# A change to a kernel

A Trainium2 kernel in raw Bass. Each change is traced through the code before it is run; then its result is given, and at the end why.

## The inputs

From the reference program:

~~~python
D_MODEL = 1024
BATCH = 1
SEQ = 512
DEPTH = 1
DEC_BATCH = 8
DEC_SEQ = 4
PAST_LEN = 4096
PAGE_SIZE = 128
MIX_WIDTH = D_MODEL
HGRN_WIDTH = MIX_WIDTH // 2
HGRN_HEADS = 4
HGRN_HEAD_DIM = HGRN_WIDTH // HGRN_HEADS
HGRN_KEY_DIM = 128
HGRN_KEY_WIDTH = HGRN_HEADS * HGRN_KEY_DIM
CONV_DIM = MIX_WIDTH - HGRN_WIDTH
CONV_GROUPS = 8
CONV_K = 3
IN_SIZES = [HGRN_KEY_WIDTH, HGRN_KEY_WIDTH, HGRN_WIDTH, HGRN_WIDTH,
            CONV_DIM, CONV_DIM, CONV_DIM]
N_IN = sum(IN_SIZES)
N_EXPERTS = 16
N_EXPERT_GROUPS = 4
EXPERTS_PER_GROUP = N_EXPERTS // N_EXPERT_GROUPS
TOP_K = 2
EXPERT_FF = 512
CHUNK = 64
ALPHA = (2 * DEPTH) ** 0.25
BETA = (8 * DEPTH) ** -0.25
LN_EPS = 1e-5
RMS_EPS = 1e-6
kernel_name = "hgrn2_shortconv_parallel_moe_decoder_step"
_drawn_inputs = setup_inputs
def setup_inputs(seed: int = 0) -> dict:
    key = jax.random.key(seed)
    ks = jax.random.split(key, 20)
    nrm = jax.random.normal
    f32 = jnp.float32
    return {
        "x_prompt": nrm(ks[0], (BATCH, SEQ, D_MODEL), f32),
        "x_sample": nrm(ks[1], (DEC_BATCH, DEC_SEQ, D_MODEL), f32),
        "state_hgrn": 0.5 * nrm(ks[2], (DEPTH, DEC_BATCH, HGRN_HEADS, HGRN_KEY_DIM, HGRN_HEAD_DIM), f32),
        "state_conv": nrm(ks[3], (DEPTH, DEC_BATCH, CONV_K - 1, CONV_DIM), f32),
        "w_in": nrm(ks[4], (DEPTH, D_MODEL, N_IN), f32) * D_MODEL ** -0.5,
        "w_out": nrm(ks[5], (DEPTH, MIX_WIDTH, D_MODEL), f32) * (MIX_WIDTH ** -0.5 * BETA),
        "lower_bounds": nrm(ks[6], (DEPTH, HGRN_KEY_WIDTH), f32),
        "hgrn_norm_g": 1.0 + 0.02 * nrm(ks[7], (DEPTH, HGRN_WIDTH), f32),
        "conv_w": nrm(ks[8], (DEPTH, CONV_K, CONV_DIM), f32) * CONV_K ** -0.5,
        "conv_norm_g": 1.0 + 0.02 * nrm(ks[9], (DEPTH, CONV_DIM), f32),
        "ln1_g": 1.0 + 0.02 * nrm(ks[10], (DEPTH, D_MODEL), f32),
        "ln1_b": 0.02 * nrm(ks[11], (DEPTH, D_MODEL), f32),
        "ln2_g": 1.0 + 0.02 * nrm(ks[12], (DEPTH, D_MODEL), f32),
        "ln2_b": 0.02 * nrm(ks[13], (DEPTH, D_MODEL), f32),
        "w_router": nrm(ks[14], (D_MODEL, N_EXPERTS), f32) * D_MODEL ** -0.5,
        "router_bias": 0.01 * nrm(ks[15], (N_EXPERTS,), f32),
        "w_gate": nrm(ks[16], (DEPTH, N_EXPERTS, D_MODEL, EXPERT_FF), f32) * D_MODEL ** -0.5,
        "w_up": nrm(ks[17], (DEPTH, N_EXPERTS, D_MODEL, EXPERT_FF), f32) * D_MODEL ** -0.5,
        "w_down": nrm(ks[18], (DEPTH, N_EXPERTS, EXPERT_FF, D_MODEL), f32) * (EXPERT_FF ** -0.5 * BETA),
    }
def setup_inputs(seed=0):
    import zlib
    import numpy as np
    out = dict(_drawn_inputs(seed))
    spreads = {}
    factors = {'ln2_g': 8.329, 'ln2_b': 7.927, 'router_bias': 3.388, 'hgrn_norm_g': 4.1}
    for name, (base, spread) in spreads.items():
        noise = np.random.default_rng([zlib.crc32(name.encode()), seed]).standard_normal(out[name].shape)
        drawn = base * np.exp(spread * noise) if base else spread * noise
        out[name] = __import__('jax').numpy.asarray(drawn.astype(out[name].dtype))
    for name, factor in factors.items():
        out[name] = (out[name] * factor).astype(out[name].dtype)
    return out
~~~

## The kernel

This version passes the check below. Parts that the changes do not touch are left out, as marked.

~~~python
from contextlib import ExitStack
import numpy as np
import concourse.bass as bass
from concourse import mybir
F32 = mybir.dt.float32
F32R = mybir.dt.float32r
U8 = mybir.dt.uint8
I32 = mybir.dt.int32
BF16 = mybir.dt.bfloat16
U32 = mybir.dt.uint32
ALU = mybir.AluOpType
ACT = mybir.ActivationFunctionType
AX = mybir.AxisListType.X
P = 128
D = 1024
KT = D // P
SEQ, DB, DS = 512, 8, 4
NS = DB * DS
T = SEQ + NS
HT = T // 2
NTT = (T + P - 1) // P
H = 4
# ... lines 23 to 28 left out
NWO = D // CW
# ... lines 30 to 33 left out
NOV = 8
NBLK = E + NOV
# ... lines 36 to 49 left out
C_ID, C_TRI, C_ONE, C_SEL, C_RST, C_SM = 0, 128, 256, 384, 416, 416 + T
C_QM = C_SM + 90
C_IO = C_QM + DB * NS
C_N = C_IO + P
SM_E16, SM_G4, SM_VAL, SM_SEQ, SM_TOK, SM_BLK = 0, 16, 20, 25, 33, 38
def constants():
# ... lines 56 to 62 left out
    t = np.arange(T)
    c[:, C_RST:C_RST + T] = np.where(t < SEQ, t % P != 0, (t - SEQ) % DS != 0)
    s = c[:, C_SM:]
    s[:, SM_E16:SM_E16 + E] = E - np.arange(E)
    s[:, SM_BLK:SM_BLK + NBLK + 1] = P * np.arange(NBLK + 1)
    s[:, SM_TOK:SM_TOK + NTT] = np.arange(NTT)[None, :] * P + p[:, None]
    c[:, C_IO:C_IO + P] = np.arange(P)[None, :]
    s[:, SM_G4:SM_G4 + TOPG] = TOPG - np.arange(TOPG)
    s[:, SM_VAL:SM_VAL + NTT] = (np.arange(NTT)[None, :] * P + p[:, None]) < T
# ... lines 72 to 79 left out
def build(nc, a):
    ctx = ExitStack()
    def sem(name):
        return ctx.enter_context(nc.semaphore(name))
    with ctx:
        x1_dram = nc.dram_tensor("x1_by_token", (T, D), F32, kind="Internal").ap()
        yg_dram = nc.dram_tensor("y_by_slot", (NBLK * P, D), F32, kind="Internal").ap()
        FW = 35472
        FA = ctx.enter_context(nc.sbuf_tensor("FA", [P, FW], F32))
# ... lines 89 to 91 left out
        ids = ctx.enter_context(nc.sbuf_tensor("ids", [P, NBLK], I32))
        slot_i = ctx.enter_context(nc.sbuf_tensor("slot_i", [P, 2 * NTT], I32))
        bank = [ctx.enter_context(nc.psum_tensor(f"bank{i}", [P, 512], F32)) for i in range(8)]
        def fa(off, n):
            return FA[:, off:off + n]
        const = fa(0, C_N)
        ident, tri = const[:, C_ID:C_ID + P], const[:, C_TRI:C_TRI + P]
        ones = const[:, C_ONE:C_ONE + P]
        groups = const[:, C_SEL:C_SEL + 32].rearrange("p (j g) -> p j g", j=4)
        reset = const[:, C_RST:C_RST + T]
        groups_t = const[0:8, C_RST:C_RST + 4 * P].rearrange("p (j c) -> p j c", j=4)
        small = const[:, C_SM:C_SM + 90]
# ... lines 104 to 111 left out
        raw += [fa(68 * K, 2048), fa(68 * K + 2 * H * T, 2048)]
        s0 = fa(32 * K, 4096).rearrange("p (b h v) -> p b h v", b=DB, h=H)
        A0 = 48 * K
        xn = fa(A0, NTT * D).rearrange("p (t n) -> p t n", t=NTT)
# ... lines 116 to 118 left out
        heads = lambda off: fa(off, H * T).rearrange("p (h t) -> p h t", h=H)
        q, k, b = heads(Q0), heads(Q0 + H * T), heads(Q0 + 2 * H * T)
        Z0 = Q0 + 3 * H * T
        z = heads(Z0)
        yc = heads(Z0)
        E0 = Z0 + H * T
        ex = [heads(E0), heads(E0 + H * T)]
        AT0 = E0 + 2 * H * T
        att = fa(AT0, H * NC * P).rearrange("p (h c t) -> p h c t", h=H, c=NC)
        att_s = fa(AT0 + H * NC * P, H * NS).rearrange("p (h t) -> p h t", h=H)
        U0 = AT0 + H * NC * P + H * NS
# ... lines 130 to 135 left out
        k_tok = fa(E0 + H * T, H * NC * P).rearrange("p (h c k) -> p h c k", h=H, c=NC)
        state = fa(E0, NC * H * P).rearrange("p (c h v) -> p c h v", c=NC, h=H)
        k_tok_s = fa(Q0 + H * T, 512).rearrange("p (h k) -> p h k", h=H)
        v_msk = fa(Q0 + H * T + 512, DB * P).rearrange("p (b v) -> p b v", b=DB)
        h_gain = fa(Q0 + H * T + 1536, 512)
        B0 = Q0 + 2 * H * T
# ... lines 142 to 144 left out
        r_conv = fa(B0 + 1024, T)[0:8, :]
        xr = fa(E0, NTT * D).rearrange("p (t n) -> p t n", t=NTT)
        ln = fa(Q0, 4 * D).rearrange("p (i n) -> p i n", i=4)
        x1T = [fa(U0, 2 * D).rearrange("p (k t) -> p k t", k=KT),
               fa(B0, 2 * D).rearrange("p (k t) -> p k t", k=KT),
# ... lines 150 to 153 left out
        off_blk = fa(B0 + 1024, 2 * NTT * NBLK).rearrange("p (s b) -> p s b", s=2 * NTT)
        in_blk = half(B0 + 1536, 2 * 2 * NTT * NBLK).rearrange("p (s i b) -> p s i b", s=2 * NTT, i=2)
        H0 = Z0 + 1024 + KT * NS
        tri_h, ones_h, iota_h, choice = half(H0, P), half(H0 + 64, P), half(H0 + 128, P), half(H0 + 192, NTT * E + E)
        row = half(H0 + 256, 2 * NTT)
# ... lines 159 to 164 stand in the diff
            fa(28 * K, NTT * D).rearrange("p (t n) -> p t n", t=NTT)
        split = [[RA[:, (8 * (2 * s + w)) * K:(8 * (2 * s + w) + 8) * K] for w in range(2)] for s in range(3)]
        xT = [RA[:, 32 * K + w * KT * T:32 * K + (w + 1) * KT * T].rearrange("p (k t) -> p k t", k=KT)
              for w in range(2)]
        xgT = [[RA[:, (48 + 8 * par + 4 * w) * K:(52 + 8 * par + 4 * w) * K].rearrange("p (k t) -> p k t", k=KT)
# ... lines 170 to 196 left out
                                                       sem("o_transposed"), sem("o_hi"), sem("o_lo"))
        s_xr, s_lnp, s_lnp2, s_wr = sem("residual_in"), sem("ln1_params_in"), sem("ln2_params_in"), sem("router_in")
        s_xr0 = sem("residual_zeroed")
        s_w, s_wc = sem("mix_out"), sem("mix_added")
        s_var, s_std, s_xgn, s_x1 = sem("ln_var"), sem("ln_std"), sem("ln_scaled"), sem("ln_out")
# ... lines 202 to 207 stand in the diff
        m_xg = [sem(f"moe_x_in{i}") for i in range(2)]
        m_t, m_th, m_tl = sem("moe_x_transposed"), sem("moe_xT_hi"), sem("moe_xT_lo")
        m_hi, m_lo, m_use = sem("moe_hi"), sem("moe_lo"), sem("moe_chunk_used")
        m_sg, m_h, m_ht, m_hh, m_hl = sem("moe_silu"), sem("moe_h"), sem("moe_h_transposed"), sem("moe_hT_hi"), sem("moe_hT_lo")
        m_ya, m_yd = sem("moe_y_act"), sem("moe_y_dve")
# ... lines 213 to 250 left out
        def tok(tt):
            return slice(tt * P, min((tt + 1) * P, T))
# ... lines 253 to 279 left out
        def gate_count(bi):
            return 2 if isinstance(bi, int) and bi == 0 else 6 * bi + 0
        def up_count(bi):
            return 4 if isinstance(bi, int) and bi == 0 else 6 * bi + 4
        def down_count(bi):
            if isinstance(bi, int) and bi == E - 1:
# ... lines 286 to 289 left out
        def count_of(bi, j):
            if isinstance(bi, int) and bi == 0:
                return {0: 1, 1: 2, 4: 3, 5: 4}[j]
            if isinstance(bi, int) and bi == E:
                return 6 * E - 2 + j - 1
            return 6 * bi + j - 1
        def slot_free_count(bi, j):
            if isinstance(bi, int) and bi == 0:
                return 1 if j == 5 else None
            if isinstance(bi, int) and bi == 1 and j < 3:
                return 2 + j
            if isinstance(bi, int) and bi == E:
# ... lines 302 to 305 left out
        def used_count(bi, j):
            if isinstance(bi, int) and bi == 0:
                return {0: 1, 1: 2, 4: 3, 5: 4}[j]
            if isinstance(bi, int) and bi == E:
                return 6 * E - 2 + j - 1
            return 6 * bi + j - 1
        def split_slot(bi, j):
            if isinstance(bi, int) and bi == 0:
                return {0: 2, 1: 0, 4: 1, 5: 2}[j]
            if isinstance(bi, int) and bi == E:
# ... lines 316 to 318 left out
        def _(sp):
            sp.dma_start(const[:, C_ID:C_ID + P], a["const_f32"][:, C_ID:C_ID + P]).then_inc(s_id, 16)
# ... lines 321 to 339 left out
            sp.dma_start(const[:, C_TRI:C_N], a["const_f32"][:, C_TRI:C_N]).then_inc(s_const, 16)
# ... lines 341 to 356 left out
            sp.dma_start(h_gain, a["hgrn_norm_g"].broadcast_to([P, 512])).then_inc(s_hg, 16)
# ... lines 358 to 362 left out
            sp.dma_start(xr[:, 0:4, :], a["x_prompt"][0].rearrange("(t p) n -> p t n", p=P)).then_inc(s_xr, 16)
            sp.dma_start(xr[0:NS, 4, :], a["x_sample"].rearrange("b t n -> (b t) n")).then_inc(s_xr, 16)
            for i, name in enumerate(("ln1_g", "ln1_b")):
                sp.dma_start(ln[:, i, :], a[name].broadcast_to([P, D])).then_inc(s_lnp, 16)
            sp.wait_ge(s_cl, 4)
            sp.dma_start(wr, a["w_router"].rearrange("(k p) e -> p k e", p=P)).then_inc(s_wr, 16)
            sp.dma_start(rt[:, 448:464], a["router_bias"].unsqueeze(0).broadcast_to([P, E])).then_inc(s_wr, 16)
            sp.wait_ge(s_s0n, 2 * H)
            sp.dma_start(a["out_hgrn_sample"][0].rearrange("b h k v -> k b h v"), s0).then_inc(s_sto, 16)
            for i, name in ((2, "ln2_g"), (3, "ln2_b")):
                sp.dma_start(ln[:, i, :], a[name].broadcast_to([P, D])).then_inc(s_lnp2, 16)
            w_gu = [a["w_gate"][0], a["w_up"][0]]
            def gu_src(which, e, c):
                w = w_gu[which][e] if isinstance(e, int) else w_gu[which][bass.ds(e, 1)].squeeze(0)
                return w[c * 512:(c + 1) * 512, :].rearrange("(p t) n -> p (t n)", t=4)
            def d_src(e, c):
                w = a["w_down"][0][e] if isinstance(e, int) else a["w_down"][0][bass.ds(e, 1)].squeeze(0)
# ... lines 380 to 398 left out
            load(2, source(4, 0, None))
            sp.wait_ge(s_on, NTT)
            for tt in range(NTT):
                sp.wait_ge(s_x1, tt + 1)
                rows = P if tt < 4 else NS
                sp.dma_start(x1_dram[tt * P:tt * P + rows, :], xr[0:rows, tt, :]).then_inc(s_x1s, 16)
            load(6, source(2, 1, 0))
            moe_loads(1, 1, (4, 5))
            moe_loads(2, 2, (0,))
            sp.wait_ge(m_t, 1)
            load(7, source(3, 1, 0))
            moe_loads(2, 2, range(1, 6))
            with sp.Fori(0, (E - 4) // RING) as i:
                for s in range(3, 3 + RING):
                    moe_loads(RING * i + s, s)
            moe_loads(E - 1, E - 1)
            moe_loads(E, E, (2, 3))
            sp.wait_ge(s_slot, 3)
            n_over = sp.value_load(itab[0:1, 0:1], min_val=0, max_val=NOV)
# ... lines 418 to 426 left out
            for tt in range(NTT):
# ... lines 428 to 431 left out
                if tt < 4:
                    sp.dma_start(a["out_prompt"][0, tt * P:(tt + 1) * P, :], xr[:, tt, :]).then_inc(s_out, 16)
                else:
                    sp.dma_start(a["out_sample"].rearrange("b t n -> (b t) n"), xr[0:NS, tt, :]).then_inc(s_out, 16)
# ... lines 436 to 440 left out
        def _(pool):
            nc.gpsimd.memset(fa(32 * K, D), 0.0).then_inc(s_zero, 1)
            pool.wait_ge(s_zero, 1)
            pool.wait_ge(s_xl, 2 * NTT)
            fill_src = fa(32 * K, D).unsqueeze(1).broadcast_to([P, NOV, D])
            pool.wait_ge(s_lo, 2)
            pool.dma_start(yg_dram[E * P:NBLK * P, :].rearrange("(b p) n -> p b n", p=P), fill_src).then_inc(s_fill, 16)
            def exponents(l):
                L, n = 1 << l, T if l < SLEVELS else SEQ
# ... lines 450 to 453 left out
                mb = mid.broadcast_to(list(bl.shape))
# ... lines 455 to 460 left out
            for (c0, c1, w) in ((0, SEQ, P), (SEQ, T, DS)):
                bv = b[:, :, c0:c1].rearrange("p h (c t) -> p h c t", t=w)
                dv = ex[0][:, :, c0:c1].rearrange("p h (c t) -> p h c t", t=w)
                last = nc.gpsimd.tensor_tensor(dv, bv[:, :, :, w - 1:w].broadcast_to(list(bv.shape)), bv, ALU.subtract)
# ... lines 465 to 467 left out
            seq_cols = const[:, C_QM:C_QM + DB * NS].rearrange("p (b t) -> p b t", b=DB)
            for h in range(H):
                last = nc.gpsimd.tensor_tensor(q_msk[:, h], q[:, h, SEQ:T].unsqueeze(1).broadcast_to([P, DB, NS]), seq_cols, ALU.mult)
            last.then_inc(s_qm, 1)
            pool.wait_ge(s_hg, 16)
            for o in (NCH - 2, NCH - 1):
                half = slice((o % 2) * CW, (o % 2) * CW + CW)
                pool.wait_ge(s_eva, act_tiles.index(tiles_of(o)[-1]) + 1)
                nc.gpsimd.tensor_tensor(sg[:, 0:4, half], sg[:, 0:4, half],
                                        h_gain[:, half].unsqueeze(1).broadcast_to([P, 4, CW]), ALU.mult)
                nc.gpsimd.tensor_tensor(sg[0:NS, 4, half], sg[0:NS, 4, half], h_gain[0:NS, half], ALU.mult).then_inc(s_sg, 1)
            seq_mask = small[0:NS, SM_SEQ:SM_SEQ + DB].unsqueeze(2).broadcast_to([NS, DB, P])
            def mask_values(h):
                nc.gpsimd.tensor_tensor(v_msk[0:NS], v_tok[0:NS, 4, h * P:(h + 1) * P].unsqueeze(1).broadcast_to([NS, DB, P]),
# ... lines 482 to 485 left out
            nc.gpsimd.memset(xr[:, 4, :], 0.0).then_inc(s_xr0, 1)
            for h in range(1, H):
                pool.wait_ge(s_sus, 2 * h)
                mask_values(h)
            def gather(bi, par):
                pool.indirect_dma_start(
                    out=xg[par], out_offset=None, in_=x1_dram,
# ... lines 493 to 501 stand in the diff
                pool.wait_ge(m_ya, bi + 1)
                pool.wait_ge(m_yd, bi + 1)
                pool.dma_start(y_slot[bi], ysb[par]).then_inc(m_st[par], 16)
            def step(bi, par):
                pool.wait_ge(m_t, bi)
                if bi < E - 1:
                    gather(bi + 1, 1 - par)
# ... lines 509 to 517 left out
            with pool.If(0 < n_over):
                for v in range(NOV):
                    with pool.If(v < n_over):
                        pool.wait_ge(m_t, E + v)
                        gather(E + v, v % 2)
# ... lines 523 to 530 left out
            for tt in range(NTT - 1):
                pool.wait_ge(s_fs, tt + 1)
                nc.gpsimd.tensor_tensor(xr[:, tt, :], xr[:, tt, :], ln[:, 3, :], ALU.add).then_inc(s_yp, 1)
# ... lines 534 to 536 left out
        def _(act):
            chain = [0]
            def link(ins):
                chain[0] += 1
                ins.then_inc(s_ac, 1)
                act.wait_ge(s_ac, chain[0])
# ... lines 543 to 561 left out
            def evacuate(o):
                for n in tiles_of(o):
# ... lines 564 to 575 left out
                    cols = [(pb[:, 0:HT], slice(0, HT)), (ps[:, 0:HT], slice(HT, T))]
# ... lines 577 to 590 left out
            for o in range(NCH + 1):
# ... lines 592 to 602 left out
                if 0 <= l < LEVELS:
                    act.wait_ge(s_d, l + 1)
                    n = T if l < SLEVELS else SEQ
                    nc.scalar.activation(ex[l % 2][:, :, 0:n], ex[l % 2][:, :, 0:n], ACT.Exp).then_inc(s_e, 1)
                if o == 9:
                    act.wait_ge(s_selt, 1)
                    act.wait_ge(s_b, H)
                    nc.scalar.activation(const[0:8, C_RST:C_RST + 4 * P], bank[7][0:8, :], ACT.Copy).then_inc(s_sel, 1)
# ... lines 611 to 687 left out
            def x_hi(bi, par):
                for c in range(2):
                    act.wait_ge(m_t, bi + 1)
# ... lines 691 to 696 left out
            def silu(bi):
                act.wait_ge(m_use, gate_count(bi))
                if not (isinstance(bi, int) and bi == 0):
# ... lines 700 to 762 left out
            for tt in range(NTT):
# ... lines 764 to 767 left out
                if tt < NTT - 1:
                    act.wait_ge(s_fr, tt + 1)
                    nc.scalar.activation(xr[:, tt, :], xr[:, tt, :], ACT.Copy, scale=rt[:, tt:tt + 1]).then_inc(s_fs, 1)
        @block.vector
        def _(dve):
            tt_, ts_, stt = nc.vector.tensor_tensor, nc.vector.tensor_scalar, nc.vector.scalar_tensor_tensor
            chain = [0]
            def link(ins):
                chain[0] += 1
                ins.then_inc(s_dv, 1)
                dve.wait_ge(s_dv, chain[0])
# ... lines 779 to 798 left out
            def evacuate(o):
                for n in tiles_of(o):
# ... lines 801 to 827 left out
                    else:
                        tt_(yc[:, h, 0:HT], yc[:, h, 0:HT], pb[:, 0:HT], ALU.mult)
                        tt_(yc[:, h, HT:T], yc[:, h, HT:T], ps[:, 0:HT], ALU.mult).then_inc(s_evd, 1)
# ... lines 831 to 838 left out
            def take_pairs(li):
                for h in range(H):
# ... lines 841 to 843 left out
                    if li == 0:
                        tt_(att[:, h, :, :], src, ident.unsqueeze(1).broadcast_to([P, NC, P]), ALU.mult).then_inc(s_pc, 1)
# ... lines 846 to 848 left out
                if li <= SLEVELS:
                    src = bank[7][0:NS, 0:H * NS].rearrange("p (h t) -> p h t", h=H)
                    if li == 0:
                        tt_(att_s[0:NS], src, ident[0:NS, 0:NS].unsqueeze(1).broadcast_to([NS, H, NS]), ALU.mult).then_inc(s_ps, 1)
                    else:
                        m = masks[0:NS, (li - 1) * P:(li - 1) * P + NS].unsqueeze(1).broadcast_to([NS, H, NS])
# ... lines 855 to 857 left out
            for o_ in range(NCH + 1):
# ... lines 859 to 868 left out
                if o_ == 3:
                    dve.wait_ge(s_eva, 4)
                    stt(ex[0][:, :, :], z[:, :, :], -1.0, z[:, :, :], ALU.mult, ALU.max).then_inc(s_abs, 1)
                if o_ == 4:
                    dve.wait_ge(s_lnf, 1)
                    link(stt(z[:, :, :], z[:, :, :], 0.0, ex[0][:, :, :], ALU.min, ALU.subtract))
                    for h in range(H):
                        nc.vector.tensor_tensor_scan(b[:, h, :], reset, z[:, h, :], 0.0, ALU.mult, ALU.add).then_inc(s_b, 1)
# ... lines 877 to 881 left out
                if o_ == NCH - 1:
# ... lines 883 to 885 left out
                    link(nc.vector.tensor_copy(s0_decay.rearrange("p (b h) -> p h b", h=H), ex[1][:, :, SEQ + DS - 1:T:DS]))
# ... lines 887 to 895 left out
            for m in range(8):
                j, cols = m // 2, slice((m % 2) * HT, (m % 2 + 1) * HT)
                dve.wait_ge(s_cbc, m + 1)
                stt(yc[:, j, cols], yc[:, j, cols], params[:, 16 + j:17 + j], bank[6 + m % 2][:, 0:HT], ALU.mult,
                    ALU.mult).then_inc(s_cf, 1)
            for c in range(NC):
# ... lines 902 to 905 left out
                else:
                    dve.wait_ge(s_st, c)
                    for h in range(H):
                        last = stt(state[:, c, h, :], state[:, c - 1, h, :], p_decay[:, h, c:c + 1], pb[:, h * P:(h + 1) * P],
                                   ALU.mult, ALU.add)
# ... lines 911 to 920 left out
            for i, tt in enumerate(range(NTT)):
# ... lines 922 to 925 left out
                nc.vector.tensor_reduce(ss[0:rows, 4 * i:4 * i + 4], o_sq[i % 2][0:rows, :].rearrange("p (h v) -> p h v", h=H),
                                        AX, ALU.add).then_inc(s_red, 1)
# ... lines 928 to 936 left out
                tt_(p3, p3, rr.unsqueeze(2).broadcast_to([rows, H, P]), ALU.mult).then_inc(s_on, 1)
# ... lines 938 to 940 left out
            def ln_gain(tt):
                dve.wait_ge(s_var, tt + 1)
                stt(xr[:, tt, :], xr[:, tt, :], mv1[:, tt, 0:1], ln[:, 0, :], ALU.subtract, ALU.mult).then_inc(s_xgn, 1)
            def ln_out(tt):
# ... lines 945 to 947 left out
                stt(xr[:, tt, :], xr[:, tt, :], rt[:, tt:tt + 1], ln[:, 1, :], ALU.mult, ALU.add).then_inc(s_x1, 1)
            def add_mix(half, tt):
# ... lines 950 to 953 left out
                dst = xr[0:rows, tt, cols]
                stt(dst, dst, ALPHA, w_bank(half, tt)[0:rows, :], ALU.mult, ALU.add).then_inc(s_wc, 1)
                dve.wait_ge(s_wc, n)
                nc.vector.bn_stats(stats[:, tt, 6 * half:6 * half + 6], xr[:, tt, cols]).then_inc(s_dv, 1)
                chain[0] += 1
            def new_states(h):
                for g in range(2):
                    dve.wait_ge(s_sus, 2 * h + g + 1)
                    for i in range(4):
                        bi = 4 * g + i
                        last = stt(s0[:, bi, h, :], s0[:, bi, h, :], s0_decay[:, bi * H + h:bi * H + h + 1],
                                   bank[1 + g][:, i * P:(i + 1) * P], ALU.mult, ALU.add)
# ... lines 966 to 969 left out
            nc.vector.tensor_copy(iota_h, const[:, C_IO:C_IO + P])
# ... lines 971 to 985 left out
            bias_b = rt[:, 448:464].unsqueeze(1).broadcast_to([P, NTT, E])
# ... lines 987 to 993 left out
            slot_f, tf, blk = rb(584, 2 * NTT), rb(600, 16), rb(616, 2 * NTT)
            bc = lambda v, n: v.unsqueeze(2).broadcast_to([P, v.shape[1], n])
# ... lines 996 to 1001 left out
            tt_(t3(r_l)[:, 0:4], bank[6][:, 0:4 * E].rearrange("p (t e) -> p t e", e=E), bias_b[:, 0:4], ALU.add)
            link(tt_(r_l[0:NS, 4 * E:NE], bank[6][0:NS, 4 * E:NE], rt[0:NS, 448:464], ALU.add))
# ... lines 1004 to 1007 left out
            tt_(pv[:, :, 0:2], p4[:, :, 0:2], p4[:, :, 2:4], ALU.add)
            tt_(pv[:, :, 2:4], p4[:, :, 0:4:2], p4[:, :, 1:4:2], ALU.add)
            tt_(pv[:, :, 4:5], p4[:, :, 0:1], p4[:, :, 3:4], ALU.add)
            link(tt_(pv[:, :, 5:6], p4[:, :, 1:2], p4[:, :, 2:3], ALU.add))
# ... lines 1012 to 1014 left out
            def first_max(out, vals, mxv, order, n):
                link(tt_(out, vals, bc(mxv, n), ALU.is_equal))
                link(tt_(out, out, order.unsqueeze(1).broadcast_to([P, NTT, n]), ALU.mult))
                link(nc.vector.tensor_reduce(tf[:, 0:NTT], out, AX, ALU.max))
                link(tt_(out, out, bc(tf[:, 0:NTT], n), ALU.is_equal))
            first_max(g3(g1), g3(gs), gm, small[:, SM_G4:SM_G4 + TOPG], TOPG)
            gmask = g1.unsqueeze(2).broadcast_to([P, NTT * TOPG, TOPG])
# ... lines 1022 to 1025 left out
            link(stt(pm, r_o1, -4.0, pm, ALU.mult, ALU.add))
            link(nc.vector.tensor_reduce(m2, t3(pm), AX, ALU.max))
            first_max(t3(r_o2), t3(pm), m2, eo, E)
            tt_(choice[:, 0:4 * E], r_o1[:, 0:4 * E], r_o2[:, 0:4 * E], ALU.add)
            tt_(choice[0:NS, 4 * E:NE], r_o1[0:NS, 4 * E:NE], r_o2[0:NS, 4 * E:NE], ALU.add).then_inc(s_oh, 1)
            link(tt_(tf[:, 8:8 + NTT], m1, m2, ALU.add))
# ... lines 1032 to 1036 left out
            full = small[:, SM_BLK + 1:SM_BLK + NTT].unsqueeze(1).broadcast_to([P, E, 4])
            link(tt_(more, cnt.unsqueeze(2).broadcast_to([P, E, 4]), full, ALU.is_gt))
            link(nc.vector.tensor_reduce(nb[:, 1:1 + E], more, AX, ALU.add))
            link(nc.vector.tensor_tensor_scan(before, ones[:, 0:E], nb[:, 0:E], 0.0, ALU.mult, ALU.add))
            tt_(t3(base), in_tile.rearrange("p (t e) -> p t e", t=NTT),
                small[:, SM_BLK:SM_BLK + E].unsqueeze(1).broadcast_to([P, NTT, E]), ALU.add)
            link(stt(tmp, before, -1.0, eo, ALU.add, ALU.add))
            link(stt(t3(over), in_tile.rearrange("p (t e) -> p t e", t=NTT), float(P),
                     tmp.unsqueeze(1).broadcast_to([P, NTT, E]), ALU.is_ge, ALU.mult))
            link(stt(rank, over, float(P), base, ALU.mult, ALU.add))
# ... lines 1047 to 1052 stand in the diff
            link(nc.vector.tensor_copy(row, ids[:, 0:n_sl]))
            link(tt_(blk, slot_f, row, ALU.subtract))
            first_slot = small[:, SM_BLK:SM_BLK + NBLK].unsqueeze(1).broadcast_to([P, n_sl, NBLK])
            link(tt_(off_blk, blk.unsqueeze(2).broadcast_to([P, n_sl, NBLK]), first_slot, ALU.subtract))
            tile_ids = small[:, SM_BLK:SM_BLK + NTT].unsqueeze(2).broadcast_to([P, NTT, NBLK])
            for n in range(2):
                sl = slice(n * NTT, (n + 1) * NTT)
                ts_(in_blk[:, sl, 0, :], off_blk[:, sl], 0.0, small[:, SM_TOK:SM_TOK + 1], ALU.is_equal, ALU.mult)
# ... lines 1061 to 1068 stand in the diff
                for v in range(NOV):
                    link(ts_(tmp, before, float(v), None, ALU.is_le))
                    link(nc.vector.tensor_reduce(tf[:, 1 + v:2 + v], tmp, AX, ALU.add))
                link(ts_(tf[:, 1:1 + NOV], tf[:, 1:1 + NOV], float(E - 1), None, ALU.min))
                nc.vector.tensor_copy(itab[:, 0:1 + NOV], tf[:, 0:1 + NOV]).then_inc(s_slot, 3)
                dve.wait_ge(s_slot, 3)
# ... lines 1075 to 1083 left out
            def x_lo(bi, par):
                for c in range(2):
                    dve.wait_ge(m_th, 2 * bi + c + 1)
                    tt_(xgT[par][1][:, 4 * c:4 * c + 4, :], bank[c][:, :].rearrange("p (k t) -> p k t", k=4),
                        f(xgT[par][0][:, 4 * c:4 * c + 4, :]), ALU.subtract).then_inc(m_tl, 1)
# ... lines 1089 to 1092 left out
            def y_half(bi, par):
                dve.wait_ge(m_use, down_count(bi))
                if not (isinstance(bi, int) and bi < 2):
                    dve.wait_ge(m_st[par], store_count(bi, par))
                nc.vector.tensor_copy(ysb[par][:, 512:D], bank[6][:, :]).then_inc(m_yd, 1)
            def hidden(bi):
                dve.wait_ge(m_use, up_count(bi))
                dve.wait_ge(m_sg, bi + 1)
                if not (isinstance(bi, int) and bi == 0):
                    dve.wait_ge(m_ht, bi)
                tt_(hbuf, silu_g, bank[3][:, :], ALU.mult).then_inc(m_h, 1)
            def step(bi, par, s=None, i=0):
                first, last = isinstance(bi, int) and bi == 0, isinstance(bi, int) and bi == E - 1
# ... lines 1106 to 1121 left out
                if first:
                    hidden(bi)
                if not last:
                    mlo(bi + 1, 1, after, i)
                if not first:
                    hidden(bi)
# ... lines 1128 to 1133 stand in the diff
            step(1, 1)
            step(2, 0)
            with dve.Fori(0, (E - 4) // RING) as i:
                for s in range(3, 3 + RING):
                    step(RING * i + s, s % 2, s, i)
            step(E - 1, 1)
# ... lines 1140 to 1144 left out
            with dve.If(0 < n_over):
                with dve.Fori(0, NOV // RING) as i:
                    for r in range(RING):
                        v, par = RING * i + r, r % 2
                        with dve.If(v < n_over):
# ... lines 1150 to 1162 left out
                            nc.vector.tensor_copy(ysb[par][:, 512:D], bank[6][:, :]).then_inc(m_yd, 1)
# ... lines 1164 to 1170 left out
            for tt in range(NTT):
                rows = P if tt < 4 else NS
                sums = [bank[i][0:rows, :] for i in sum_banks(tt)]
                out = xr[0:rows, tt, :]
# ... lines 1175 to 1181 left out
                for g in range(2):
                    last = stt(out[:, 512 * g:512 * g + 512], sums[g], mv1[0:rows, tt, 0:1],
# ... lines 1184 to 1189 left out
            stt(out, out, rt[0:rows, tt:tt + 1], ln[0:rows, 3, :], ALU.mult, ALU.add).then_inc(s_y1, 1)
        @block.tensor
        def _(pe):
            mm, tr = nc.tensor.matmul, nc.tensor.transpose
# ... lines 1194 to 1208 left out
            def project_first():
# ... lines 1210 to 1212 left out
                for hf in range(2):
                    if hf:
                        pe.wait_ge(s_lo, 1)
                    for n in range(2):
# ... lines 1217 to 1219 left out
                        for kt in range(4 * hf, 4 * hf + 4):
                            for i, (w_, x_) in enumerate(((wh, 0), (wh, 1), (wl, 0))):
                                first, end = kt == 0 and i == 0, kt == KT - 1 and i == 2
                                lhs = w_[:, kt, n * P:(n + 1) * P]
                                mm(pb[:, 0:HT], lhs, xT[x_][:, kt, 0:HT], start=first, stop=end)
                                last = mm(ps[:, 0:HT], lhs, xT[x_][:, kt, HT:T], start=first, stop=end)
# ... lines 1226 to 1229 left out
            def project(o):
                pe.wait_ge(s_lo, o + 1)
                wh, wl = chunk_weights(o % 2, 0), chunk_weights(o % 2, 1)
                for n in tiles_of(o):
# ... lines 1234 to 1237 left out
                    if kind in TOKEN_MAJOR:
                        rows = P if j < 4 else NS
                        for kt in range(KT):
                            for i, (x_, w_) in enumerate(((0, wh), (0, wl), (1, wh))):
                                last = mm(pb[0:rows, 0:CW], xT[x_][:, kt, tok(j)], w_[:, kt, :],
                                          start=(kt == 0 and i == 0), stop=(kt == KT - 1 and i == 2))
                    else:
                        for kt in range(KT):
                            for i, (w_, x_) in enumerate(((wh, 0), (wh, 1), (wl, 0))):
                                first, end = kt == 0 and i == 0, kt == KT - 1 and i == 2
                                lhs = w_[:, kt, j * P:(j + 1) * P]
                                mm(pb[:, 0:HT], lhs, xT[x_][:, kt, 0:HT], start=first, stop=end)
                                last = mm(ps[:, 0:HT], lhs, xT[x_][:, kt, HT:T], start=first, stop=end)
# ... lines 1251 to 1254 left out
            def spread(m):
# ... lines 1256 to 1259 left out
                mm(bank[6 + m % 2][:, 0:HT], groups_t[:, m // 2, :], r_conv[:, (m % 2) * HT:(m % 2 + 1) * HT],
                   start=True, stop=True).then_inc(s_cbc, 1)
            def pairs(li):
# ... lines 1263 to 1268 left out
                if li <= SLEVELS:
                    if li:
                        pe.wait_ge(s_ps, li)
                    for h in range(H):
                        last = mm(bank[7][0:NS, h * NS:(h + 1) * NS], lf[:, h, SEQ:T], rf[:, h, SEQ:T], start=True, stop=True)
                for h in range(H):
# ... lines 1275 to 1277 left out
                    for c in range(NC):
                        cols = slice(c * P, (c + 1) * P)
                        last = mm(bank[4 + p % 3][:, cols], lf[:, h, cols], rf[:, h, cols], start=True, stop=True)
                    last.then_inc(s_p, 1)
            for o_ in range(NCH):
# ... lines 1283 to 1300 left out
                if o_ == 12:
                    pe.wait_ge(s_kx, 1)
                    for m in range(H + 1):
# ... lines 1304 to 1308 left out
                        else:
                            for h in range(H):
                                last = tr(bank[4][0:NS, h * P:(h + 1) * P], k[:, h, SEQ:T], ident)
# ... lines 1312 to 1315 left out
                    for g in range(2):
                        for j in range(4):
                            last = mm(bank[6 + g][0:8, 0:HT], groups[:, j, :], sq[:, j, g * HT:(g + 1) * HT],
# ... lines 1319 to 1323 left out
            def update(c):
                if c >= 2:
                    pe.wait_ge(s_st, c - 1)
                for h in range(H):
                    last = mm(bank[4 + c % 2][:, h * P:(h + 1) * P], k_tok[:, h, c, :], v_tok[:, c, h * P:(h + 1) * P],
                              start=True, stop=True)
                last.then_inc(s_su, 1)
            def prompt_o(c):
# ... lines 1332 to 1334 left out
                for h in range(H):
                    vh = slice(h * P, (h + 1) * P)
                    last = mm(bank[c][:, vh], att[:, h, c, :], v_tok[:, c, vh], start=True, stop=(c == 0))
                    if c:
                        last = mm(bank[c][:, vh], q[:, h, cols], state[:, c - 1, h, :], start=False, stop=True)
# ... lines 1340 to 1358 left out
            for h in range(H):
                vh = slice(h * P, (h + 1) * P)
                mm(bank[6][0:NS, vh], att_s[0:NS, h, :], v_tok[0:NS, 4, vh], start=True, stop=False)
                for bi in range(DB):
                    last = mm(bank[6][0:NS, vh], q_msk[:, h, bi, :], s0[:, bi, h, :], start=False, stop=(bi == DB - 1))
# ... lines 1364 to 1367 left out
            def mix(half, conv, tt):
# ... lines 1369 to 1372 left out
                for kt in range(4):
                    for i, (x_, w_) in enumerate(((0, wh), (0, wl), (1, wh))):
                        last = mm(w_bank(half, tt)[0:rows, :], xT[x_][:, k0 + kt, tok(tt)], w_[:, kt, :],
                                  start=(conv and kt == 0 and i == 0), stop=(not conv and kt == 3 and i == 2))
                last.then_inc(s_w, 1)
            def sample_updates(h):
                pe.wait_ge(s_vm, h + 1)
                for g in range(2):
                    if h:
                        pe.wait_ge(s_s0n, 2 * h + g - 1)
                    mm(bank[1 + g][:, :], k_tok_s[0:NS, h, :], v_msk[0:NS, 4 * g:4 * g + 4, :],
# ... lines 1384 to 1400 left out
            def logits(tt):
                rows, c0 = P if tt < 4 else NS, (tt % 2) * P
                pe.wait_ge(s_1c, 2 * tt + 2)
                for kt in range(KT):
                    last = mm(bank[6][0:rows, tt * E:(tt + 1) * E], x1T[tt // 2][:, kt, c0:c0 + rows], wr[:, kt, :],
                              start=(kt == 0), stop=(kt == KT - 1))
                return last
            def turn_x1(tt):
                pe.wait_ge(s_x1, tt + 1)
                rows = P if tt < 4 else NS
                for hf in range(2):
# ... lines 1412 to 1414 left out
                    for j in range(4):
                        kt = 4 * hf + j
                        last = tr(x1t_bank(m)[:, j * rows:(j + 1) * rows], xr[0:rows, tt, kt * P:(kt + 1) * P],
# ... lines 1418 to 1440 left out
            def keep_clock(n):
                idle = RA[:, 32 * K + KT * T:32 * K + KT * T + 640]
                for _ in range(n):
                    mm(bank[0][:, :], idle[:, 512:640], idle[:, 0:512], start=True, stop=True)
            keep_clock(16)
            pe.wait_ge(s_oh, 1)
            mm(bank[4][:, 0:NE + E], tri_h, choice, start=True, stop=False)
            for j in range(1, NTT + 1):
# ... lines 1449 to 1454 stand in the diff
                    rows, i = P if tt < 4 else NS, n * NTT + tt
                    for w in range(2):
                        last = mm(bank[5][:, 0:NBLK], row_hot[0:rows, i, :], in_blk[0:rows, i, w, :],
# ... lines 1458 to 1466 stand in the diff
                last.then_inc(m_t, 1)
            def gate_up(out, par, slot, c, wait):
                pe.wait_ge(m_lo, wait)
                w = [split[slot][i].rearrange("p (t n) -> p t n", t=4) for i in range(2)]
                for t in range(4):
                    kt = 4 * c + t
                    for i, (x_, w_) in enumerate(((0, 0), (0, 1), (1, 0))):
                        last = mm(out[:, :], xgT[par][x_][:, kt, :], w[w_][:, t, :],
                                  start=(kt == 0 and i == 0), stop=(kt == KT - 1 and i == 2))
                last.then_inc(m_use, 1)
            def down(slot, c, wait):
                pe.wait_ge(m_lo, wait)
                w = [split[slot][i].rearrange("p (t n) -> p t n", t=2) for i in range(2)]
                for t in range(2):
                    kt = 2 * c + t
                    for i, (x_, w_) in enumerate(((0, 0), (0, 1), (1, 0))):
                        for g in range(2):
                            last = mm(bank[5 + g][:, :], hT[x_][:, kt, :], w[w_][:, t, 512 * g:512 * g + 512],
                                      start=(kt == 0 and i == 0), stop=(kt == 3 and i == 2))
                last.then_inc(m_use, 1)
            def h_turn(bi):
                pe.wait_ge(m_h, bi + 1)
                if not (isinstance(bi, int) and bi == 0):
# ... lines 1490 to 1494 left out
            def down_ready(bi):
                pe.wait_ge(m_hl, bi + 1)
                if not (isinstance(bi, int) and bi == 0):
                    pe.wait_ge(m_ya, bi)
                    pe.wait_ge(m_yd, bi)
            def step(bi, par):
                first, last = isinstance(bi, int) and bi == 0, isinstance(bi, int) and bi == E - 1
                pe.wait_ge(m_tl, 2 * bi + 2)
# ... lines 1503 to 1508 left out
                if not first:
                    down_ready(bi - 1)
                    down(2, 0, count_of(bi, 2))
                    down(0, 1, count_of(bi, 3))
                if not last:
# ... lines 1514 to 1521 stand in the diff
            with pe.Fori(0, (E - 4) // 2) as i:
                step(2 * i + 3, 1)
                step(2 * i + 4, 0)
            step(E - 1, 1)
            h_turn(E - 1)
# ... lines 1527 to 1531 left out
            with pe.If(0 < n_over):
                with pe.Fori(0, NOV // 2) as i:
                    for par in range(2):
                        v = 2 * i + par
                        with pe.If(v < n_over):
                            base = 6 * E + 6 * v
                            x_turn(E + v, par)
                            pe.wait_ge(m_tl, 2 * (E + v) + 2)
# ... lines 1540 to 1550 left out
            def weigh(tt, d, src, first, last):
                rows = P if tt < 4 else NS
                for g, i in enumerate(sum_banks(tt)):
                    ins = mm(bank[i][0:rows, :], diag[0:rows, d, 0:rows], src[0:rows, tt, 512 * g:512 * g + 512],
# ... lines 1555 to 1557 left out
            for tt in range(3):
                weigh(tt, 0, xr, True, False)
            pe.wait_ge(m_ya, E)
            pe.wait_ge(m_yd, E)
            weigh(3, 0, xr, True, False)
            pe.wait_ge(s_diag, 1 + 2 * NTT)
            for tt in range(NTT):
                if tt == 4:
                    pe.wait_ge(s_fg, 1)
                    weigh(4, 0, xr, True, False)
# ... lines 1568 to 1573 left out
_OUTS = [("out_prompt", (1, SEQ, D)), ("out_sample", (DB, DS, D)), ("out_hgrn_prompt", (1, 1, H, P, P)),
# ... lines 1575 to 1589 left out
~~~

## The check

Each version is built for the chip and then run in the instruction-level simulator with its race detector on. The run must end, and the outputs must be finite and agree with the reference within bounds. A version can fail by a data race, a semaphore race, a deadlock, NaN or inf, wrong values, a read of memory that it has not written, or a refusal by the build. The simulator fills memory that was never written with NaN and refuses most reads of bytes that still belong to an earlier tile.

## Change 1, to the kernel above

~~~diff
--- before.py
+++ after.py
@@ -159,6 +159,7 @@
         xg = [fa(56 * K, D), fa(60 * K, D)]
         wr = fa(Z0, KT * E).rearrange("p (k e) -> p k e", k=KT)
         silu_g, hbuf = fa(64 * K, 512), fa(66 * K, 512)
+        one_hot = [fa(AT0 + NTT * D - 2 * H * T + i * NTT * P, NTT * P).rearrange("p (t r) -> p t r", t=NTT) for i in range(2)]
         ysb = [fa(U0, D), fa(U0 + D, D)]
         diag = fa(Z0, (1 + 2 * NTT) * P).rearrange("p (i r) -> p i r", i=1 + 2 * NTT)
         y_a, y_b = fa(8 * K, NTT * D).rearrange("p (t n) -> p t n", t=NTT), \
@@ -202,6 +203,7 @@
         s_1t, s_1c, s_lg = sem("x1_transposed"), sem("x1T_copied"), sem("logits_token_major")
         s_rl, s_re = sem("logit_shifted"), sem("logit_exp")
         s_oh, s_rk, s_slot = sem("choice"), sem("rank"), sem("slots")
+        s_m0 = sem("rows_of_expert0")
         s_hot, s_tab, s_ids, s_x1s = sem("slot_indicators"), sem("token_table"), sem("token_ids"), sem("x1_stored")
         s_dv, s_ac = sem("dve_chain"), sem("act_chain")
         m_raw = [sem(f"moe_raw_in{i}") for i in range(NRAW)]
@@ -493,9 +495,7 @@
                     in_offset=bass.IndirectOffsetOnAxis(ap=ids[:, bi:bi + 1].bitcast(U32), axis=0)).then_inc(m_xg[par], 16)
             pool.wait_ge(s_x1s, 16 * NTT)
             pool.wait_ge(s_ids, 1)
-            gather(0, 0)
             gather(1, 1)
-            pool.wait_ge(m_t, 1)
             gather(2, 0)
             y_slot = yg_dram.rearrange("(b p) n -> b p n", p=P)
             def store(bi, par):
@@ -1047,6 +1047,12 @@
             both = rt[:, 88 + 2 * NE:88 + 4 * NE].rearrange("p (n x) -> p n x", n=2)
             link(tt_(prod.rearrange("p (n x) -> p n x", n=2), both, rank.unsqueeze(1).broadcast_to([P, 2, NE]), ALU.mult))
             link(nc.vector.tensor_reduce(slot_f, prod.rearrange("p (s e) -> p s e", e=E), AX, ALU.add))
+            rows0 = const[:, C_IO:C_IO + P]
+            link(tt_(one_hot[0], rows0.unsqueeze(1).broadcast_to([P, NTT, P]),
+                     slot_f[:, 0:NTT].unsqueeze(2).broadcast_to([P, NTT, P]), ALU.is_equal))
+            for tt in range(NTT):
+                stt(one_hot[1][:, tt, :], rows0, slot_f[:, NTT + tt:NTT + tt + 1], one_hot[0][:, tt, :],
+                    ALU.is_equal, ALU.add).then_inc(s_m0, 1)
             n_sl = 2 * NTT
             link(nc.vector.tensor_copy(slot_i[:, :], slot_f))
             link(ts_(ids[:, 0:n_sl], slot_i[:, :], P - 1, None, ALU.bitwise_and))
@@ -1061,8 +1067,6 @@
                 stt(in_blk[:, sl, 1, :], off_blk[:, sl], 0.0, tile_ids, ALU.is_equal, ALU.mult)
                 tt_(row_hot[:, sl], iota_h.unsqueeze(1).broadcast_to([P, NTT, P]),
                     row[:, sl].unsqueeze(2).broadcast_to([P, NTT, P]), ALU.is_equal).then_inc(s_hot, 1)
-            dve.wait_ge(s_tab, 1)
-            nc.vector.tensor_copy(ids[:, :], bank[5][:, 0:NBLK]).then_inc(s_ids, 1)
             def overflow_table():
                 link(tt_(before, before, nb[:, 1:1 + E], ALU.add))
                 link(nc.vector.tensor_copy(tf[:, 0:1], before[:, E - 1:E]))
@@ -1128,6 +1132,8 @@
             first_lo(0)
             first_lo(1)
             first_lo(2)
+            dve.wait_ge(s_tab, 1)
+            nc.vector.tensor_copy(ids[:, :], bank[5][:, 0:NBLK]).then_inc(s_ids, 1)
             overflow_table()
             x_lo(0, 0)
             step(0, 0)
@@ -1449,6 +1455,15 @@
                 last = mm(bank[4][:, j * E:NE + E], ones_h, choice[:, 0:NE + E - j * E], start=False, stop=(j == NTT))
             last.then_inc(s_rk, 1)
             keep_clock(12)
+            pe.wait_ge(s_m0, NTT)
+            pe.wait_ge(s_x1, NTT)
+            for c in range(2):
+                for t in range(4):
+                    for tt in range(NTT):
+                        rows = P if tt < 4 else NS
+                        last = mm(bank[c][:, t * P:(t + 1) * P], xr[0:rows, tt, c * 512 + t:(c + 1) * 512:4],
+                                  one_hot[1][0:rows, tt, :], start=(tt == 0), stop=(tt == NTT - 1))
+            last.then_inc(m_t, 1)
             for n in range(2):
                 pe.wait_ge(s_hot, n + 1)
                 for tt in range(NTT):
@@ -1458,9 +1473,8 @@
                                   start=(i == 0 and w == 0), stop=(i == 2 * NTT - 1 and w == 1))
             last.then_inc(s_tab, 1)
             def x_turn(bi, par):
-                pe.wait_ge(m_xg[par], 8 * (bi - par) + 16)
-                if not (isinstance(bi, int) and bi == 0):
-                    pe.wait_ge(m_tl, 2 * bi)
+                pe.wait_ge(m_xg[par], 8 * (bi - par) + 16 * par)
+                pe.wait_ge(m_tl, 2 * bi)
                 for c in range(2):
                     for t in range(4):
                         last = tr(bank[c][:, t * P:(t + 1) * P], xg[par][:, c * 512 + t:(c + 1) * 512:4], ident)
@@ -1514,8 +1528,6 @@
                     x_turn(bi + 1, 1 - par)
                 gate_up(bank[3], par, split_slot(bi, 4), 0, count_of(bi, 4))
                 gate_up(bank[3], par, split_slot(bi, 5), 1, count_of(bi, 5))
-            keep_clock(28)
-            x_turn(0, 0)
             step(0, 0)
             step(1, 1)
             step(2, 0)
~~~

### Trace

**1. The diff, hunk by hunk.**
- Layout: `one_hot[0..1]`, fp32 [128, 5, 128] each, inside `FA` behind `xr`.
- Semaphores: `s_m0`.
- Pool: `gather(0, 0)` and `pool.wait_ge(m_t, 1)` go; `gather(1, 1)` and `gather(2, 0)` stay.
- DVE: writes both `one_hot` tiles from `slot_f`; five increments of `s_m0`.
- DVE: the `s_tab` wait, the `ids` copy and `s_ids` move behind `first_lo(0..2)`.
- PE: 40 matmuls into banks 0 and 1, then `m_t` += 1, ahead of the table matmuls.
- PE: `x_turn` gets new counts; `keep_clock(28)` and `x_turn(0, 0)` go.

**2. Where `one_hot` lies.** `T = 544` and `H*T = 2176`. `AT0 = E0 + 4352`, so the start `AT0 + 5120 - 4352 = AT0 + 768` equals `E0 + 5120`, the end of `xr`. Two tiles of 640 words end at `AT0 + 2048`. That is the old `att`, which ends there; `U0` is 128 words further. PE's `att` reads feed the normalised output, hence `x1` and the logits, before DVE forms `slot_f`. Lines 130-135 and 150-153 are left out, so no claim is made about names placed there.

**3. Values.** `rows0` is the iota 0..127. A token whose slot lies in 0..127 gets a one in that column. The `stt` adds the second choice; the two choices are different experts, so at most one lands in block 0. `link` orders `one_hot[0]` before its read. PE waits `s_m0 >= 5` and `s_x1 >= 5`. For c=0, t=0, the stationary is `xr[0:rows, tt, 0:512:4]`, 128 columns; the moving operand is [rows, 128]; the output is [128, 128]. This is the transposed gather that `tr` made. Only 32 rows are used for tt=4. Empty slots become zero columns, finite. Both operands are fp32.

**4. Do four groups in one bank damage each other?** Each `start` clears written bits over the whole bank, as the Trainium skill's PSUM page says, but the previous group has already finished its five matmuls and its data stays. The columns are disjoint, so the sums are right. Bank 0 was last read by DVE in `add_mix`, bank 1 by DVE in `new_states` and by the `x1T` copies; `s_m0` and the `s_1c` waits in `logits` precede.

**5. Gather counts.** `x_turn(1,1)`: 0+16 = 16, first gather on `m_xg[1]`. `x_turn(2,0)`: 16, first gather on `m_xg[0]`. `x_turn(3,1)`: 16+16 = 32, the second odd one. `x_turn(14,0)`: 112 = 7·16, for blocks 2 to 14. Overflow v=0: 128 = 8·16; v=1: 128+16 = 144 = 9·16. All match. The `m_tl` wait for bi=1 is 2, supplied by `x_lo(0,0)`. Gather 2 needs no `m_t` wait, since nobody now reads `xg[0]` before it lands.

**6. Can the moved `ids` copy deadlock?** DVE does `first_lo(0..2)`, then waits `s_tab`. PE needs `s_m0` and `s_hot`, both raised earlier on DVE, for the table. Nothing in that cycle depends on `s_ids`. Bank 5 is next overwritten by `down`, after `down_ready(0)`, whose `m_hl` depends on the `x_lo(0,0)` behind the copy. Both close.

**7. `keep_clock` against the early `m_t`.** `idle` is `RA` from 32K+4352, inside `xgT[0][0]` (with K=256, words 12544..13184 in 12288..13312). ACT's `x_hi(0)` writes there after `m_t >= 1`. The last remaining `keep_clock(12)` is ahead of the increment on PE, and matmuls complete in program order. Removing `keep_clock(28)` was needed here.

**8. Who else waits for `m_t >= 1`?** SP has `sp.wait_ge(m_t, 1)` followed by `load(7, source(3, 1, 0))`. What did this wait cover? Formerly count 1 meant `x_turn(0,0)`, hence gather 0, `s_ids`, `s_tab`, and the end of every table matmul. Now count 1 comes just before `pe.wait_ge(s_hot, n + 1)` and the reads of `row_hot` and `in_blk`.

**9. Where does load 7 write?** `raw += [fa(68 * K, 2048), fa(68 * K + 2 * H * T, 2048)]` appends the last two raw buffers. A `split` half of 8K words holds a [4, 512] chunk, 2048 words, so K=256. `xn` ends at 48K + 5120 = 68K. The first appended buffer fits `Q0`, holding `ln[:, 0:2]`, which explains why `load(6)` follows the `s_x1` waits. The second then is `Q0 + 2*H*T = B0`, words `B0..B0+2048`. The defining line of `Q0` is left out, but the sizes agree: `Q0 + 7*2176 = U0`, and 17408 + 15232 = 32640, leaving 2832 words of `FW` for the U part. `off_blk` is at `B0+1024`, 240 words; `in_blk` is at `B0+1536`, 2·2·5·24 = 480 halves, 240 words. Both lie inside that buffer.

**10. Does another wait hold load 7 back?** Before it come `moe_loads(1, 1, (4, 5))` and `moe_loads(2, 2, (0,))`. With eight buffers, loads 8, 9 and 10 reuse buffers 0, 1 and 2, whose release would follow block 0's first three splits, `first_lo(0..2)`. The waiting lines (380-398) are left out. Even granting them, `first_lo(2)` comes after the DVE writes of `in_blk`, which orders those. It no longer comes after `dve.wait_ge(s_tab, 1)`, because that wait moved below it. So neither path to SP contains the table matmuls. Buffer 7 has no earlier occupant to wait for.

**11. The resulting pair.** PE after `m_t = 1`: waits `s_hot`, then reads `in_blk[0:rows, i, w, :]` 20 times. SP after `m_t >= 1`: DMA writes weights of expert 0's down projection over `B0..B0+2048`. No printed semaphore runs from `s_tab` to that DMA. A DMA landing early would corrupt token ids; landing late gives right numbers, but remains unordered.

**12. Weighing.** Arithmetic, counts, banks and progress hold. The early `m_t` releases SP's reuse of the `in_blk` bytes, and the move of the `s_tab` wait removes the second route that might have covered it. The remaining doubt is the unprinted body of `load` and the line of `Q0`. The forecast is a data race between the raw-weight DMA and PE's table matmuls; wrong values would only follow from it.

Verdict before the run: it fails with a data race (chance of passing: 17 in 100).

### Result

The version failed with a data race.

~~~text
RaceCondition: Single-core race (core 0)
WRITE(FA) without proper synchronization with prior op READ(FA) which is PE instruction #2168, but this WRITE is only synchronized with PE instructions through #2167. The current op is SDMA packets on HWDGE queue of SP (qSPDynamicHW) engines 0,1,2,3,4,5,6,7,8,9,10,11,12,13,14,15 (#64 on engine 0).
Prior Instruction I-5456 :  PE Matmult wait:S[slot_indicators]>=1 out=[dt.float32@bank5_set:[[512, 128], [1, 24]]] in=[dt.bfloat16@FA_set+46592:[[70944, 128], [1, 24]], dt.bfloat16@FA_set+43520:[[70944, 128], [1, 128]]] start_tensor_calc=True stop_tensor_calc=False tile_size=(128, 128) tile_position=(0, 0) 
Current Instruction I-155 :  SP DMACopy wait:S[moe_x_transposed]>=1 out=[dt.float32@FA_set+21760:[[35472, 128], [1, 2048]]] in=[dt.float32@w_down_set+262144:[[2048, 128], [1, 2048]]] queue=qSPDynamicHW mode=Copy oob_is_err=True cce_op=AluOpType.bypass single_packet=False ant_dge_precooked=True  update:S[moe_raw_in7]+=16
~~~

## Trying a fix

Steps 8 to 11 found this fault. PE instruction #2168 waits `slot_indicators` >= 1 and reads `row_hot` at word 21760 and `in_blk` at 23296; the SP write of `moe_raw_in7` covers 21760 to 23808 behind only `moe_x_transposed` >= 1. SP needs `s_tab`, which follows every such read.

~~~diff
--- before.py
+++ after.py
@@ -408,5 +408,5 @@
             moe_loads(1, 1, (4, 5))
             moe_loads(2, 2, (0,))
-            sp.wait_ge(m_t, 1)
+            sp.wait_ge(s_tab, 1)
             load(7, source(3, 1, 0))
             moe_loads(2, 2, range(1, 6))
~~~

`s_tab` rises on the last table matmul, and PE completes matmuls in program order, so load 7 follows every read of `row_hot` and `in_blk`, and the DVE writes through `s_hot`. It also follows the matmul that raises `m_t`. The table needs no load from 7 onward, so no cycle appears. The early `m_t` and the moved `ids` copy stay. The risk left is an overlap of `one_hot` with a name in left-out lines, or a second reader or writer that the first race hid. Chance of passing: 82 in 100.

The patched version passed the check.

The run confirms that the race is gone and that no second fault shows in the simulator; the patched version was not run on a chip. The patch cures the fault and keeps the early `m_t`. It gives up overlap of load 7 with the table matmuls. "behind only `moe_x_transposed` >= 1" holds for the DMA instruction's own wait; SP had also passed `sp.wait_ge(s_x1, tt + 1)`.

## Why change 1 failed

The rule comes from the code: bytes that one engine reads may be refilled by another only behind a semaphore that follows their last read. In the passing kernel, the first `m_t` increment came from `x_turn(0, 0)`, behind gather 0, `s_ids`, `s_tab` and therefore every table matmul. A chip would be exposed too: engines synchronize only through semaphores, and the DMA could replace the tables before PE reads them. How often it would happen was not run.

The trace in hindsight. Steps 8, 9 and 11 decided it. The message settles the doubts over `Q0` and over the wait that `load` puts on this load. Step 9 named `off_blk` and `in_blk` but not `row_hot`, which starts exactly where the load does. Step 10 rested on left-out lines for buffer reuse and for what `first_lo` releases; step 4's last readers of the banks also rest partly on left-out lines. The patched version's pass bears out, for the paths that ran, the counts of step 5 and the progress of step 6 in the simulator.

To carry over. When a change raises a semaphore earlier, list every waiter on that count and the reads and writes its old position covered. Here, once the `s_tab` wait had moved below `first_lo(0..2)`, a load into reused bytes relied on `m_t` following the table matmuls.
